# A change to a kernel

A Trainium2 kernel in raw Bass. Each change is traced through the code before it is run; then its result is given, and at the end why.

## The inputs

From the reference program:

~~~python
D_MODEL = 1024
BATCH = 1
SEQ = 1024
DEPTH = 1
D_MIX = D_MODEL
SB_HEAD_DIM = 64
D_SB = D_MIX // 2
SB_HEADS = D_SB // SB_HEAD_DIM
BLOCK_Q = 128
D_LRU = D_MIX // 4
LRU_BLOCKS = 4
LRU_BLOCK = D_LRU // LRU_BLOCKS
LRU_CONV_WIDTH = 4
LRU_C = 8.0
D_CONF = D_MIX // 4
CONF_CONV_WIDTH = 31
D_IN = 3 * D_SB + 2 * D_LRU + 2 * D_CONF
N_GROUPS = 4
EXPERTS_PER_GROUP = 8
N_EXPERTS = N_GROUPS * EXPERTS_PER_GROUP
TOP_K_FINE = 2
D_EXPERT = D_MODEL // 2
MOE_BLOCK = 256
EPS = 1e-6
DEPTH_2 = 2
GRID_W = 64
CTX_LEN = 256
DEEPNORM_ALPHA = (2 * DEPTH_2) ** 0.25
DEEPNORM_BETA = (8 * DEPTH_2) ** -0.25
LN_EPS = 1e-6
N_EVEN = (DEPTH_2 + 1) // 2
N_ODD = DEPTH_2 // 2
GLA_HEADS = 4
GLA_DK = 64
GLA_DV = 128
GLA_QK_W = GLA_HEADS * GLA_DK
GLA_V_W = GLA_HEADS * GLA_DV
GLA_GATE_RANK = 16
GLA_TAU = 16.0
GLA_CHUNK = 64
MLA_HEADS = 8
MLA_NOPE = 64
MLA_ROPE = 32
MLA_V = 64
MLA_Q_RANK = 256
MLA_KV_RANK = 128
MLA_V_W = MLA_HEADS * MLA_V
MLA_SCALE = (MLA_NOPE + MLA_ROPE) ** -0.5
def setup_inputs(seed=0):
    out = dict(first_inputs(seed))
    for name, value in second_inputs(seed + 1).items():
        if name != "x":
            out[name + "_2"] = value
    return out
def setup_inputs(seed=0):
    import zlib
    import numpy as np
    out = dict(_drawn_inputs(seed))
    spreads = {}
    factors = {'k_norm_g': 2.785,
     'lru_ba': 8.0,
     'lru_bx': 6.201,
     'conf_ln_b': 4.255,
     'conf_pw_b': 2.903,
     'ctx_2': 8.0,
     'c_ctx_2': 4.153,
     'ada_b_2': 5.148,
     'gla_b_2': 8.0,
     'gla_norm_g_2': 8.0,
     'mla_q_norm_g_2': 8.0,
     'mla_w_uq_2': 6.905,
     'mla_kv_norm_g_2': 8.0,
     'sgu_b_2': 4.841}
    for name, (base, spread) in spreads.items():
        noise = np.random.default_rng([zlib.crc32(name.encode()), seed]).standard_normal(out[name].shape)
        drawn = base * np.exp(spread * noise) if base else spread * noise
        out[name] = jnp.asarray(drawn.astype(out[name].dtype))
    for name, factor in factors.items():
        out[name] = (out[name] * factor).astype(out[name].dtype)
    return out
~~~

## The kernel

This version passes the check below. Parts that the changes do not touch are left out, as marked.

~~~python
from contextlib import ExitStack
import concourse.bass as bass
from concourse import mybir
F32 = mybir.dt.float32
F32R = mybir.dt.float32r
I32 = mybir.dt.int32
U32 = mybir.dt.uint32
ALU = mybir.AluOpType
ACT = mybir.ActivationFunctionType
AX = mybir.AxisListType.X
ADD, SUB, MUL, MAX, MIN = ALU.add, ALU.subtract, ALU.mult, ALU.max, ALU.min
EPS = 1e-6
# ... lines 13 to 16 left out
    def up(self, *key):
        self.n += self.step
        assert not Signal.settled or self.count[key] == self.n, (self.sem, key)
        self.count[key] = self.n
        return self.sem, self.step
    def at(self, *key):
        return self.sem, self.count[key] if Signal.settled else self.count.get(key, 0)
# ... lines 24 to 26 left out
    def up(self, *key):
        return self.base.up(self.stage, *key)
    def at(self, *key):
        return self.base.at(self.stage, *key)
# ... lines 31 to 42 left out
    def wait_ge(self, sem, value):
        if value > self.had.get(id(sem), 0):
            self.had[id(sem)] = value
            self.e.wait_ge(sem, value)
    def then(self, ins, sig, *key):
        ins.then_inc(*sig.up(*key))
        self.wait_ge(*sig.at(*key))
class Ring:
    def __init__(self, banks):
        self.banks, self.bank, self.before, self.empty = banks, {}, {}, {}
        self.start()
    def start(self):
        self.at, self.held = {}, {}
    def take(self, key, order):
        n = self.at.get(order, 0)
        self.at[order] = n + 1
        return self.take_bank(key, order[n % len(order)])
    def take_bank(self, key, b):
        self.bank[key] = b
        self.before[key] = self.held.get(b)
        self.held[b] = key
        return self.banks[b]
    def ps(self, *key):
        return self.banks[self.bank[key]]
    def emptied(self, *key):
        return self.empty.get(self.before[key], [])
    def frees(self, key, *counts):
        self.empty[key] = list(counts)
# ... lines 71 to 73 left out
T = 1024
NT = 8
D = 1024
# ... lines 77 to 90 left out
    same = (s // 64) == (t // 64)
# ... lines 92 to 122 left out
def build(nc, A, out):
    constants_at = {}
    at = 0
# ... lines 126 to 132 left out
    with ctx:
        MEM = ctx.enter_context(nc.sbuf_tensor("mem", [128, 401 * K4 // 2], F32))
        mem_at = nc.sbuf_base - 401 * K4 * 2
        CS = ctx.enter_context(nc.sbuf_tensor("cst", [128, NC - 256], F32))
        SM = ctx.enter_context(nc.sbuf_tensor("small", [128, 552], F32))
        PSM = ctx.enter_context(nc.psum_tensor("psm", [128, 8, 512], F32))
        PB = Ring([PSM[:, i, :] for i in range(8)])
# ... lines 140 to 146 left out
        def mem(kb, shape, p=128):
            n = 1
            for s in shape:
                n *= s
            o = round(kb * K4)
            ap = MEM[0:p, o:o + n]
            if len(shape) == 2:
                ap = ap.rearrange("p (a b) -> p a b", a=shape[0])
            if len(shape) == 3:
                ap = ap.rearrange("p (a b c) -> p a b c", a=shape[0], b=shape[1])
            return ap
# ... lines 158 to 163 left out
        def cst(name):
            o, n = constants_at[name]
            return CS[:, o:o + n]
# ... lines 167 to 172 left out
        def mm(p, o, l, r, start, stop):
            return p.e.matmul(o, l, r, start=start, stop=stop, skip_group_check=True)
# ... lines 175 to 179 left out
        def take(p, *key, order=ALL):
            ps = PB.take(key, order)
            for count in PB.emptied(*key):
                p.wait_ge(*count)
            return ps
        def take_bank(p, b, *key):
            ps = PB.take_bank(key, b)
            for count in PB.emptied(*key):
                p.wait_ge(*count)
            return ps
# ... lines 190 to 196 left out
        def rsqrt(p, o, src, n, s, *key):
            p.then(p.e.activation(o, src, ACT.Ln, scale=1.0 / n, bias=epsc[0:o.shape[0], 0:1]), s, "ln", *key)
            return p.e.activation(o, o, ACT.Exp, scale=-0.5)
        X = mem(0, [NT, D])
# ... lines 201 to 242 left out
            def frees(self, i, count):
                self.free[i] = count
# ... lines 245 to 263 left out
        slot_in = {kb: load(f"slot{kb}_in") for kb in (64, 72, 80, 88, 96, 104, 112, 128, 144, 147, 160)}
        def piece(kb, src, col, n=256):
# ... lines 266 to 276 left out
        mv = small(16)
        mvv = mv.rearrange("p (t k) -> p t k", k=2)
        rs8 = small(8)
        nb8 = small(8)
        sq8 = small(8)
        def bn_row(p, s, i, src, arrived=None):
# ... lines 283 to 287 left out
            p.e.bn_aggr(mvv[:, i, :], b).then_inc(*s.up("mv", i))
        class Turned:
# ... lines 290 to 310 left out
            def mean_square_vector(self, p, q=None):
                a, b = self.part(q)[0], self.part(q)[-1] + 1
                p.wait_ge(*self.dve.at("mv", b - 1))
                if not self.center:
                    p.then(p.e.tensor_tensor(sq8[:, a:b], mvv[:, a:b, 0], mvv[:, a:b, 0], MUL), self.dve, "sq", q)
                    p.e.tensor_tensor(sq8[:, a:b], sq8[:, a:b], mvv[:, a:b, 1], ADD).then_inc(*self.dve.up("ms", q))
            def stats_scalar(self, p, q=None):
                a, b = self.part(q)[0], self.part(q)[-1] + 1
                if not self.center:
                    p.wait_ge(*self.dve.at("ms", q))
                    src = sq8[:, a:b]
                else:
                    p.wait_ge(*self.dve.at("mv", b - 1))
                    src = mvv[:, a:b, 1]
                rsqrt(p, rs8[:, a:b], src, 1, self.act, "rs", q).then_inc(*self.act.up("rs", q))
            def center_vector(self, p, q=None):
                a, b = self.part(q)[0], self.part(q)[-1] + 1
                p.wait_ge(*self.act.at("rs", q))
                p.e.scalar_tensor_tensor(nb8[:, a:b], mvv[:, a:b, 0], -1.0, rs8[:, a:b], MUL, MUL).then_inc(*self.dve.up("nb", q))
            def norm_vector(self, p, q=None):
                if self.center:
                    p.wait_ge(*self.dve.at("nb", q))
                p.wait_ge(*self.act.at("rs", q))
# ... lines 334 to 340 left out
            def norm_scalar(self, p, q=None):
                if self.center:
                    p.wait_ge(*self.dve.at("nb", q))
                p.wait_ge(*self.act.at("rs", q))
# ... lines 345 to 402 left out
        XRP = mem(160, [2, 1027])
# ... lines 404 to 549 left out
        def qk_tail_tensor(p, k):
            ps = take(p, "qs", k, order=SB_ if k < 14 else LB_)
            p.wait_ge(*in_act.at("sq", k))
            mm(p, ps[:, :], cst("bd64"), sqb[k % 4], True, True).then_inc(*in_pe.up("qs", k))
        SPLIT_AT = {1: 5, 5: 6, 9: 7, 13: 8, 14: 9}
        def project_scalar(p, lru, conf):
# ... lines 556 to 578 left out
            for k, (e, half) in enumerate(QKT):
# ... lines 580 to 582 left out
                p.e.activation(sqb[k % 4], PB.ps("qk", k), ACT.Square).then_inc(*in_act.up("sq", k))
# ... lines 584 to 600 left out
        def qk_tail_scalar(p, k):
# ... lines 602 to 604 left out
            rsqrt(p, rb[k % 2], PB.ps("qs", k), 64, in_act, "r", k).then_inc(*in_act.up("r", k))
# ... lines 606 to 673 left out
        def lru_scalar(p):
# ... lines 675 to 680 left out
            for j in range(2):
                LT = XRP[:, j, 0:1024]
# ... lines 683 to 709 left out
                p.e.activation(LT, LT, ACT.Exp, scale=0.5).then_inc(*lru_act.up("root", j))
                for _ in range(4):
                    yield
        def lru_vector(p):
# ... lines 714 to 729 left out
            for j in range(2):
                LT = XRP[:, j, 0:1024]
                for _ in range(5):
                    yield
                for half in range(2):
                    s0 = slice(512 * half, 512 * half + 512)
                    p.wait_ge(*lru_act.at("2t", j, half))
                    p.e.tensor_tensor(LT[:, s0], LT[:, s0], LTM, SUB).then_inc(*lru_dve.up("one", j, half))
# ... lines 738 to 752 left out
        def conf_tensor(p):
# ... lines 754 to 760 left out
            for half in range(2):
                p.wait_ge(*conf_act.at("sq", half, 1))
# ... lines 763 to 765 left out
                s0 = slice(512 * half, 512 * half + 512)
                p.wait_ge(*conf_dve.at("silu", half, 1))
                p.wait_ge(*pw_in.at())
                for j in range(2):
                    cb = take(p, "cw", half, j, order=AZ)
                    mm(p, cb[:, :], pw[:, 0, 128 * j:128 * j + 128], CA[:, 0, s0], True, False)
                    mm(p, cb[:, :], pw[:, 1, 128 * j:128 * j + 128], CA[:, 1, s0], False, True).then_inc(*conf_pe.up("pw", half, j))
# ... lines 773 to 775 left out
        def conf_scalar(p):
            for _ in range(62):
                yield
            for half in range(2):
                s0 = slice(512 * half, 512 * half + 512)
                for j in range(2):
# ... lines 782 to 784 left out
                    p.e.activation(CQ[:, j, :], CA[:, j, s0], ACT.Square).then_inc(*conf_act.up("sq", half, j))
# ... lines 786 to 790 left out
                rsqrt(p, CR, PB.ps("cs", half), 256, conf_act, "r", half).then_inc(*conf_act.up("r", half))
                PB.frees(("cs", half), conf_act.at("ln", "r", half))
                for j in range(2):
                    p.wait_ge(*conf_dve.at("ln", half, j))
                    p.e.activation(CQ[:, j, :], CA[:, j, s0], ACT.Sigmoid).then_inc(*conf_act.up("e", half, j))
# ... lines 796 to 804 left out
        def conf_vector(p):
# ... lines 806 to 818 left out
            for half in range(2):
                s0 = slice(512 * half, 512 * half + 512)
# ... lines 821 to 826 left out
            for half in range(2):
                s0 = slice(512 * half, 512 * half + 512)
# ... lines 829 to 833 left out
                for j in range(2):
                    p.wait_ge(*conf_act.at("e", half, j))
                    p.e.tensor_tensor(CA[:, j, s0], CA[:, j, s0], CQ[:, j, :], MUL).then_inc(*conf_dve.up("silu", half, j))
# ... lines 837 to 858 left out
        wo_act, wo_dve, wo_pe = [Later(x, "wo") for x in (at_act, at_dve, at_pe)]
        def attention_sync(p):
# ... lines 861 to 864 left out
            for i in range(NT):
                if i == 6:
                    p.wait_ge(*wo_dve.at(1))
                p.e.dma_start(X[:, i, :], xs[:, i, :]).then_inc(*x_in[i].up("again"))
# ... lines 869 to 898 left out
                        out_sums_tensor(p, 0, t, take_bank(p, (7, 0)[t], "on", 0, t))
        def keys_tensor(p, s):
            hp, qt = ITEMS[s]
            n = 128 * qt + 128
            for c in range(1 + qt // 4):
# ... lines 904 to 907 left out
                for h in range(2):
                    q0 = 64 * h
# ... lines 910 to 957 left out
        def attention_scalar(p, conf):
# ... lines 959 to 961 left out
            p.e.activation(STEP[:, 383:384], cst("ident")[:, 127:128], ACT.Copy).then_inc(*at_act.up("step"))
# ... lines 963 to 1026 left out
        def left_vector(p, s):
# ... lines 1028 to 1031 left out
            for h in range(2):
                keep = KP[s % 3][:, h, 0:n][:, ::-1]
                p.e.tensor_tensor_scan(keep, keep, zero.broadcast_to([128, n]), 1.0, MUL, ADD).then_inc(*at_dve.up("left", s, h))
# ... lines 1035 to 1048 left out
        NSQ = [mem(kb, [512]) for kb in (TB, TB + 2, TB + 4, TB + 6, 144, 146, 148, 150)]
        NR = [mem(kb, [512]) for kb in (152, 154, 156, 158, 152, 154)]
        YH = [rounded(48 + 4 * j, 1024) for j in range(8)]
# ... lines 1052 to 1057 stand in the diff
        def out_sums_tensor(p, half, t, ps):
            j0, j1 = GROUPS[t]
            for j in range(j0, j1):
                p.wait_ge(*on_act.at("sq", half, j))
                last = mm(p, ps[:, :], cst("ones"), NSQ[j], j == j0, j == j1 - 1)
            last.then_inc(*on_pe.up("sum", half, t))
        def attention_read(p):
            p.wait_ge(*at_pe.at("pv", N_AT // 2 - 1))
        def out_squares_scalar(p, half, t):
            j0, j1 = GROUPS[t]
            if half:
                p.wait_ge(*on_pe.at("sum", 0, t))
            for j in range(j0, j1):
                p.e.activation(NSQ[j], yt(j)[:, 512 * half:512 * half + 512], ACT.Square).then_inc(*on_act.up("sq", half, j))
# ... lines 1072 to 1077 left out
        def out_rsqrt(p, half, t):
            j0, j1 = GROUPS[t]
            p.wait_ge(*on_pe.at("sum", half, t))
            rsqrt(p, NR[3 * half + t], PB.ps("on", half, t), 128 * (j1 - j0), on_act, half, t).then_inc(*on_act.up("r", half, t))
# ... lines 1082 to 1089 left out
        def out_lo_vector(p, half, t):
            s0 = slice(512 * half, 512 * half + 512)
            j0, j1 = GROUPS[t]
            for j in range(j0, j1):
                p.wait_ge(*on_act.at("hi", half, j))
                p.e.tensor_tensor(YL[j][:, s0], yt(j)[:, s0], YH[j][:, s0].bitcast(F32), SUB).then_inc(*on_dve.up("lo", half, j))
        def w_out_part(p, i, q, js, ps, first, end):
            for j in js:
                last = mm3(p, ps[:, :], Y2, WO2_, j, slice(128 * i, 128 * i + 128), slice(512 * q, 512 * q + 512),
                           first and j == js[0], end and j == js[-1])
            if end:
                last.then_inc(*wo_pe.up(i, q))
        def w_out_tensor(p):
            own, mixed = (4, 5, 6, 7), (0, 1, 2, 3)
            p.wait_ge(*wo_dve.at(7))
            for i in range(3):
                for q in range(2):
                    ps = take(p, "wo", i, q)
                    for j in own:
                        p.wait_ge(*on_dve.at("lo", 0, j))
                        w_out_part(p, i, q, (j,), ps, j == own[0], False)
                    if i == 0 and q == 0:
                        out_sums_tensor(p, 0, 2, take(p, "on", 0, 2))
            p.wait_ge(*wo_dve.at(3))
            p.wait_ge(*on_dve.at("lo", 0, 3))
            for i in range(3):
                for q in range(2):
                    w_out_part(p, i, q, mixed, PB.ps("wo", i, q), False, True)
                if i == 0:
                    for t in range(3):
                        out_sums_tensor(p, 1, t, take(p, "on", 1, t))
# ... lines 1121 to 1127 stand in the diff
                out_hi_scalar(p, 0, t)
            p.wait_ge(*at_dve.at("y", N_AT // 2 - 1))
            out_squares_scalar(p, 0, 2)
# ... lines 1131 to 1141 left out
        def w_out_vector(p):
# ... lines 1143 to 1151 left out
            for i in range(NT):
                p.wait_ge(*x_in[i].at("again"))
                for q in range(2):
                    s_ = slice(512 * q, 512 * q + 512)
                    p.wait_ge(*wo_pe.at(i, q))
                    p.e.tensor_tensor(X[:, i, s_], PB.ps("wo", i, q), X[:, i, s_], ADD).then_inc(*wo_dve.up("x", i, q))
                    PB.frees(("wo", i, q), wo_dve.at("x", i, q))
                if i == 0:
                    for t in range(3):
                        out_rows_vector(p, 1, t)
                    for t in range(3):
# ... lines 1163 to 1175 stand in the diff
            p.e.dma_start(cnd[:, 0:8], A["c_2"][0].rearrange("(p c) -> p c", c=8)).then_inc(*cond_in.up("c"))
            p.e.dma_start(cnd[:, 8:16], A["c_ctx_2"].rearrange("(p c) -> p c", c=8)).then_inc(*cond_in.up("all"))
            p.wait_ge(*on_pe.at("sum", 1, 2))
            p.e.memset(SCP, 0.0).then_inc(*ada_pool_.up("zero"))
        def ada_silu(p):
            p.wait_ge(*cond_in.at("all"))
# ... lines 1182 to 1195 stand in the diff
                    if a < b:
                        p.e.dma_start(dst[:, a - n0:b - n0],
                                      A["ada_w_2"][l].rearrange("(p c) n -> p c n", c=8)[:, 2 * k + h, a - 3072 * l:b - 3072 * l]
                                      ).then_inc(*ada_slot(i).up("ada", i, h, l))
# ... lines 1200 to 1210 stand in the diff
                ada_fetch(p, i)
        def ada_tensor(p, i0, i1):
            for i in range(i0, i1):
                g, k = i // 4, i % 4
                ps = take_bank(p, 5 + g, "ada", g) if k == 0 else PB.ps("ada", g)
                if k == 0:
                    p.wait_ge(*ada_act.at("silu"))
# ... lines 1218 to 1224 stand in the diff
                        last = mm(p, ps[32 * j:32 * j + 32, :], SCP[:, 2 * k + h, :], mem(ADA_AT[i][h], [2048])[:, 512 * j:512 * j + 512],
                                  False, k == 3 and h == 1)
# ... lines 1227 to 1232 stand in the diff
                n = 4 * g + j
# ... lines 1234 to 1310 stand in the diff
            for s in shape:
                n *= s
# ... lines 1313 to 1316 left out
        L = tmp(8, 36)
        LC, LF = L[:, :, 0:4], L[:, :, 4:36]
        i4 = cst("iota")[:, 0:4].unsqueeze(1).broadcast_to([128, 8, 4])
        i32_ = cst("iota")[:, 0:32].unsqueeze(1).broadcast_to([128, 8, 32])
# ... lines 1321 to 1338 left out
        def onehot(p, o, i, v, n, iota, idx, *key):
            p.then(p.e.tensor_tensor(o, i, bcast(v, n), ALU.is_equal), rt_dve, "eq", *key)
            p.then(p.e.tensor_scalar(o, o, -64.0, 64.0, MUL, ADD), rt_dve, "far", *key)
            p.then(p.e.tensor_tensor(o, o, iota, ADD), rt_dve, "at", *key)
            p.then(p.e.tensor_reduce(idx, o, AX, MIN), rt_dve, "first", *key)
# ... lines 1344 to 1347 left out
            p.then(p.e.tensor_scalar(o, o, 12582912.0, None, SUB), rt_dve, "whole", *key)
        def router_vector(p):
            e = p.e
            p.wait_ge(*n2_pe.at("tokens"))
            for q in range(2):
                last = e.tensor_copy(L[:, 4 * q:4 * q + 4, :], PB.ps("tokens", q)[:, 0:144].rearrange("p (a b) -> p a b", a=4))
            p.then(last, rt_dve, "logits")
            for q in range(2):
                PB.frees(("tokens", q), rt_dve.at("logits"))
            p.then(e.tensor_reduce(mc, LC, AX, MAX), rt_dve, "mc")
            e.tensor_tensor(ec, LC, bcast(mc, 4), SUB).then_inc(*rt_dve.up("ec"))
# ... lines 1359 to 1362 left out
            p.then(e.tensor_copy(mask.rearrange("p a (g e) -> p a g e", g=4), oc.unsqueeze(3).broadcast_to([128, 8, 4, 8])),
# ... lines 1364 to 1400 left out
            p.then(e.scalar_tensor_tensor(OV, PO, -float(CAP), CAPS.unsqueeze(1).broadcast_to([128, 8, 32]), ADD, ALU.is_ge), rt_dve, "over")
            p.then(e.tensor_tensor(OV, OV, BO.unsqueeze(1).broadcast_to([128, 8, 32]), MUL), rt_dve, "moved")
            p.then(e.tensor_tensor(PO, PO, OV, ADD), rt_dve, "slot")
            p.then(e.scalar_tensor_tensor(PO, RANK.unsqueeze(1).broadcast_to([128, 8, 32]), 128.0, PO, MUL, ADD), rt_dve, "place")
            for k, o in enumerate((o1, o2)):
                p.then(e.tensor_tensor(OV, PO, o, MUL), rt_dve, "of", k)
# ... lines 1407 to 1410 left out
            p.then(e.tensor_tensor(RH, cst("iota")[:, 0:NBLK].unsqueeze(1).broadcast_to([128, 16, NBLK]),
                                   BLK.unsqueeze(2).broadcast_to([128, 16, NBLK]), ALU.is_equal), rt_dve, "in block")
            e.tensor_tensor(RH, RH, cst("row").unsqueeze(2).broadcast_to([128, 16, NBLK]), MUL).then_inc(*rt_dve.up("row in block"))
            p.wait_ge(*rt_dve.at("slot in block"))
            for i in range(4):
                s_ = slice(4 * i, 4 * i + 4)
                e.tensor_tensor(SL[:, s_, :], cst("iota").unsqueeze(1).broadcast_to([128, 4, 128]),
                                SLOT[:, s_].unsqueeze(2).broadcast_to([128, 4, 128]), ALU.is_equal).then_inc(*rt_dve.up("in slot", i))
            io15 = cst("iota")[:, 0:15].unsqueeze(2).broadcast_to([128, 15, 32])
            p.then(e.tensor_tensor(EB, NVI.unsqueeze(1).broadcast_to([128, 15, 32]), io15, ALU.is_le), rt_dve, "eb")
# ... lines 1421 to 1442 left out
            p.then(e.tensor_reduce(SPARE, RIVAL, AX, ADD), rt_dve, "order")
# ... lines 1444 to 1448 left out
            p.then(p.e.scalar_tensor_tensor(ROW, ps, -1.0, ROW, ADD, ADD), rt_dve, "row")
# ... lines 1450 to 1462 left out
        def router_tensor(p):
            ps = take(p, "pos", order=FEW)
# ... lines 1465 to 1468 left out
            ps = take(p, "tot", order=FEW)
            p.wait_ge(*rt_dve.at("tot"))
            mm(p, ps[:, 0:32], cst("ones"), TOT, True, True).then_inc(*rt_pe.up("tot"))
        def table_tensor(p):
            ps = take(p, "tab", order=FEW)
# ... lines 1474 to 1478 left out
        def rows_pool(p):
            p.wait_ge(*n2_dve.at("h", 7))
# ... lines 1481 to 1500 left out
        for n, (nm, c, w) in turns:
            if n < NMB:
                for q in range(2):
                    for m, rank in enumerate(BLOCKS[n]):
# ... lines 1505 to 1509 left out
        WE = Pieces("experts", pieces, slot_in)
# ... lines 1511 to 1520 left out
        y_out = [load("y0_out"), load("y1_out")]
        moe_pe, moe_act, moe_dve, moe_pool = sig("moe_pe"), sig("moe_act"), sig("moe_dve"), sig("moe_pool")
# ... lines 1523 to 1530 stand in the diff
                if rank not in whose:
                    p.wait_ge(*rt_dve.at("experts in order"))
# ... lines 1533 to 1538 left out
                WE.fetch(p, i, *first.get(i, []), found=found)
# ... lines 1540 to 1544 left out
        def gather(p, n):
# ... lines 1546 to 1549 left out
            p.e.indirect_dma_start(out=XGB[k], out_offset=None, in_=h2d,
                                   in_offset=bass.IndirectOffsetOnAxis(ap=TAB[:, BLOCK_AT[n]:BLOCK_AT[n] + 1].bitcast(U32), axis=0),
                                   bounds_check=T - 1, oob_is_err=False).then_inc(*rows_in[k].up(n))
        def scatter(p, n):
# ... lines 1554 to 1556 left out
            p.e.indirect_dma_start(out=y2d, out_offset=bass.IndirectOffsetOnAxis(ap=TROW[:, BLOCK_AT[n]:BLOCK_AT[n] + 1].bitcast(U32), axis=0),
                                   in_=YBE[k], in_offset=None, bounds_check=2 * T - 1, oob_is_err=False).then_inc(*y_out[k].up(n))
        def experts_pool(p):
            p.wait_ge(*rt_dve.at("tab"))
            p.wait_ge(*h2_out.at(3))
            p.wait_ge(*h2_rest_out.at(7))
            gather(p, 0)
            p.wait_ge(*ada_pe.at(11))
# ... lines 1565 to 1586 left out
        def turn_tensor(p, n):
            k = n % 2
            p.wait_ge(*rows_in[k].at(n))
            for q in range(2):
                ps = take_bank(p, q, "x", n, q)
                for c in range(4):
                    last = p.e.transpose(ps[:, 128 * c:128 * c + 128], XGB[k][:, 4 * q + c::8], cst("ident"))
# ... lines 1594 to 1600 left out
        def block_products(p, n, ps, x, xf, mine, c, s_, first, end):
# ... lines 1602 to 1795 left out
        def overflow_pool(p):
            for k in range(2):
                p.e.memset(XGO[k], 0.0).then_inc(*ov_pool.up(k))
            for b in range(NOV):
# ... lines 1800 to 1803 left out
                p.e.indirect_dma_start(out=XGO[k], out_offset=None, in_=h2d,
                                       in_offset=bass.IndirectOffsetOnAxis(ap=TAB[:, NMB + b:NMB + b + 1].bitcast(U32), axis=0),
                                       bounds_check=T - 1, oob_is_err=False).then_inc(*ov_rows[k].up(b))
# ... lines 1807 to 1809 left out
        def overflow_scatter(p, b):
# ... lines 1811 to 1813 left out
            p.e.indirect_dma_start(out=y2d, out_offset=bass.IndirectOffsetOnAxis(ap=TROW[:, NMB + b:NMB + b + 1].bitcast(U32), axis=0),
                                   in_=YBE[k], in_offset=None, bounds_check=2 * T - 1, oob_is_err=False).then_inc(*ov_y[k].up(b))
# ... lines 1816 to 1895 left out
        def moves_pool(p, tiles_):
            for i in tiles_:
                p.e.tensor_copy(XC[i], X[:, i, :]).then_inc(*moe_pool.up("moved", i))
# ... lines 1899 to 2065 left out
        def values_by_chunks(p, tiles_, w, nrm, group, order, then=None):
# ... lines 2067 to 2134 left out
        def latents_tensor(p):
            for t, (src, gain, nj, o, n, k) in enumerate(LATENTS):
                yield
                ps = take(p, "lat", t)
                for j in range(nj):
                    p.wait_ge(*ln_act.at("sq", k + j))
# ... lines 2141 to 2143 left out
        def latents_scalar(p):
# ... lines 2145 to 2151 left out
            for t, (src, gain, nj, o, n, k) in enumerate(LATENTS):
                for j in range(nj):
                    if t >= 3:
                        p.wait_ge(*ln_pe.at(t - 2))
                    p.e.activation(MSQ[(k + j) % 4][:, 0:n], src[:, j, o:o + n], ACT.Square).then_inc(*ln_act.up("sq", k + j))
# ... lines 2157 to 2160 left out
                rsqrt(p, MR[t % 2][:, 0:n], PB.ps("lat", t)[:, 0:n], 128 * nj, ln_act, t).then_inc(*ln_act.up("r", t))
# ... lines 2162 to 2623 left out
            p.e.tensor_copy(SS[:, state_order(k)[0], :], PB.ps("s0", u)[:, 0:128]).then_inc(*gl_dve.up("s", u, 0))
# ... lines 2625 to 2639 left out
        def gla_norm_vector(p, tau, heads):
            for n_ in heads:
                h, s0 = 2 * tau + n_ // 2, slice(512 * (n_ % 2), 512 * (n_ % 2) + 512)
# ... lines 2643 to 2671 left out
        ROPES = [(g_, half) for g_ in range(2) for half in range(2)]
# ... lines 2673 to 2768 left out
                    p.e.activation(MV[:, a, :], PB.ps("mv", a), ACT.Copy).then_inc(*up_act.up("mv", a))
# ... lines 2770 to 2778 left out
        def turned_queries_scalar(p, a, b):
            k, s0 = ROPES.index((a, b)), slice(512 * b, 512 * b + 512)
            p.wait_ge(*up_dve.at("qr", k))
            for q in (1, 3):
                p.e.activation(QT[64:96, 4 * a + q, s0], RQ[k % 2][32 * q:32 * q + 32, :], ACT.Copy).then_inc(*up_act.up("qt", k, q))
        def up_vector(p):
            gla_read(p)
            p.wait_ge(*rope_in.at())
            for half in range(2):
                s0 = slice(512 * half, 512 * half + 512)
# ... lines 2789 to 2793 left out
                p.e.tensor_tensor(RT1[64:96, :], PB.ps("kr", half)[64:96, :], ROP[64:96, 1, s0], MUL).then_inc(*up_dve.up("krs", half))
# ... lines 2795 to 2798 left out
            for name, a, b in UP:
# ... lines 2800 to 2809 left out
                elif name == "rope":
                    k, s0 = ROPES.index((a, b)), slice(512 * b, 512 * b + 512)
                    p.wait_ge(*up_pe.at("qp", k))
                    p.wait_ge(*(up_dve.at("qr", k - 1) if k else up_dve.at("kr", 1)))
                    p.e.tensor_tensor(RT1, PB.ps("qp", k), ROP[:, 1, s0], MUL).then_inc(*up_dve.up("qs", k))
# ... lines 2815 to 2818 left out
                    p.e.tensor_copy(QT[64:96, 4 * a + 2, s0], RQ[k % 2][64:96, :]).then_inc(*up_dve.up("qt", k))
# ... lines 2820 to 2838 left out
        def up_done(p):
            p.wait_ge(*up_pe.at("mv", 9))
            p.wait_ge(*up_act.at("mv", 9))
# ... lines 2842 to 2881 left out
        def ones_scalar(p, n):
            P, hd = divmod(n, 2)
            p.e.activation(KHI[P][hd][96:97, :], cst("ones")[96:97, 0:1].broadcast_to([1, 1280]), ACT.Copy).then_inc(*ml_act.up("ones", P, hd))
# ... lines 2885 to 2981 left out
        def scores_of_pair(p, t):
            hp, half, i = STEPS[t]
            P, s0, k0 = hp % 2, slice(512 * half, 512 * half + 512), slice(128 * i, 128 * i + 128)
            for hd in range(2):
# ... lines 2986 to 2993 left out
                mm(p, ps[:, :], KLO[h][0:96, k0], QHI[P][hd][0:96, s0], False, True).then_inc(*ml_pe.up("s", t, hd))
# ... lines 2995 to 3006 left out
        def values_tensor(p, t):
# ... lines 3008 to 3011 left out
            p.wait_ge(*up_act.at("mv", 9))
# ... lines 3013 to 3019 left out
        def sums_tensor(p, t):
# ... lines 3021 to 3023 left out
            ps = PB.ps("sum", hp, half)
# ... lines 3025 to 3031 left out
            last.then_inc(*ml_pe.up("sum", t))
        def latent_scalar(p):
            p.wait_ge(*up_pe.at("mv", 9))
            for t in range(len(STEPS) + 6):
# ... lines 3036 to 3047 left out
                if 0 <= t - 5 < 80 and STEPS[t - 5][2] == 9:
                    hp, half, i = STEPS[t - 5]
                    p.wait_ge(*ml_pe.at("sum", t - 5))
                    if hp + half:
                        p.wait_ge(*ml_dve.at("o", *((hp, 0) if half else (hp - 1, 1))))
                    p.then(p.e.activation(RSUM, PB.ps("sum", hp, half), ACT.Ln), ml_act, "ln", hp, half)
# ... lines 3054 to 3068 left out
        def latent_pool(p):
            up_done(p)
            for t, (hp, half, i) in enumerate(STEPS[:-1]):
                if i % 5:
# ... lines 3073 to 3077 left out
                    if i % 5 == 1:
                        if g == 15:
                            p.wait_ge(*ml_dve.at("y", 2, 1))
                        elif g >= 2:
                            p.wait_ge(*ml_pe.at("sum", 5 * g - 6))
# ... lines 3083 to 3087 left out
        class Post:
# ... lines 3089 to 3105 left out
            def rows_sync(self, p):
                l = self.layer
                p.wait_ge(*ada_out.at(11))
                p.e.dma_start(self.G, ada_d[l, 0:1, 2048:3072].broadcast_to([128, 1024])).then_inc(*self.rows_in[0].up())
                p.e.dma_start(self.P1, A["post_ln_g_2"][l:l + 1, :].broadcast_to([128, 1024])).then_inc(*self.rows_in[1].up())
                p.e.dma_start(self.P2, A["post_ln_b_2"][l:l + 1, :].broadcast_to([128, 1024])).then_inc(*self.rows_in[2].up())
# ... lines 3112 to 3155 left out
            def scalar(self, p, beside=lambda i: None):
                for i in range(NT):
                    p.wait_ge(*self.dve.at("mv", i))
                    rsqrt(p, rs8[:, i:i + 1], mvv[:, i, 1:2], 1, self.act, i).then_inc(*self.act.up("r", i))
# ... lines 3160 to 3167 left out
            def vector(self, p, beside=lambda i: None):
                self.before(p)
                p.wait_ge(*self.rows_in[0].at())
                for i in range(NT):
# ... lines 3172 to 3184 left out
                    p.e.scalar_tensor_tensor(nb8[:, i:i + 1], mvv[:, i, 0:1], -1.0, rs8[:, i:i + 1], MUL, MUL).then_inc(*self.dve.up("nb", i))
# ... lines 3186 to 3207 left out
        def latent_done(p):
            p.wait_ge(*ml_dve.at("y", 3, 1))
            p.wait_ge(*ml_pe.at("pv", 79))
            p.wait_ge(*ml_pe.at("sum", 79))
# ... lines 3212 to 3246 left out
        def odd_sync(p):
            for i in range(NT):
# ... lines 3249 to 3253 left out
                p.e.dma_start(x3d[i], X[:, i, :]).then_inc(*x_in[i].up("kept again"))
            p.wait_ge(*nO.pe.at(0, 7))
            p.e.dma_start(DFC, A["k_small"][:, NC - 256:NC]).then_inc(*dfc_in.up())
            p.e.dma_start(SGUB, A["sgu_b_2"].rearrange("a g t -> a (g t)").broadcast_to([128, 512])).then_inc(*sgub_in.up())
# ... lines 3258 to 3331 left out
        def odd_scalar(p):
# ... lines 3333 to 3351 left out
            for n, (name, j0) in enumerate(CHANNELS):
                if n == 4:
                    p.wait_ge(*od_dve.at("mv", 31))
                    rsqrt(p, VR, VMV[:, :, 1], 1, od_act, "v").then_inc(*od_act.up("vr"))
# ... lines 3356 to 3416 left out
        def odd_vector(p):
# ... lines 3418 to 3429 left out
            for i in range(8):
                p.wait_ge(*od_act.at("v", i))
                for g_ in range(4):
                    n_ = 4 * i + g_
                    p.then(p.e.bn_stats(VST[:, n_, :], VT[:, i, 128 * g_:128 * g_ + 128]), od_dve, "bn", n_)
                    p.e.bn_aggr(VMV[:, n_, :], VST[:, n_, :]).then_inc(*od_dve.up("mv", n_))
# ... lines 3436 to 3493 left out
        def spatial_vector(p):
            p.wait_ge(*sgub_in.at())
            for g_ in range(4):
                for half in range(2):
                    k = 2 * g_ + half
                    u = UT[:, g_, half_of(half)]
                    bb = SGUB[:, 128 * g_:128 * g_ + 128].unsqueeze(1).broadcast_to([128, 4, 128])
# ... lines 3501 to 3530 left out
        def out_sync(p):
# ... lines 3532 to 3537 left out
            p.wait_ge(*h2_out.at(3))
            p.wait_ge(*h2_rest_out.at(7))
# ... lines 3540 to 3557 left out
        def tensor(e):
# ... lines 3559 to 3561 left out
            project_tensor(p, lru_tensor(p), conf)
            attention_tensor(p, conf)
# ... lines 3564 to 3572 stand in the diff
            even_tensor(p, latents_tensor(p))
            gla_tensor(p)
# ... lines 3575 to 3637 left out
        for engine in (tensor, scalar, vector, gpsimd, sync):
# ... lines 3639 to 3665 left out
~~~

## The check

Each version is built for the chip and then run in the instruction-level simulator with its race detector on. The run must end, and the outputs must be finite and agree with the reference within bounds. A version can fail by a data race, a semaphore race, a deadlock, NaN or inf, wrong values, a read of memory that it has not written, or a refusal by the build. The simulator fills memory that was never written with NaN and refuses most reads of bytes that still belong to an earlier tile.

## Change 1, to the kernel above

~~~diff
--- before.py
+++ after.py
@@ -1052,6 +1052,7 @@
         YL = [rounded(32 + 4 * j if j < 4 else 152.25 + 4 * j, 1024) for j in range(8)]
         Y2, WO2_ = Two(YH, YL), Two(WH, WL)
         GROUPS = ((4, 6), (6, 8), (0, 4))
+        WOB = (0, 1, 2, 3)
         on_pe, on_act, on_dve = sig("on_pe"), sig("on_act"), sig("on_dve")
         def yt(j):
             return YT[:, j, :] if j < 4 else YB[:, j - 4, :] if j < 6 else YC[:, j - 6, :]
@@ -1121,7 +1122,13 @@
             for i in range(3, NT):
                 p.wait_ge(*on_dve.at("lo", i // 4, 3))
                 for q in range(2):
-                    w_out_part(p, i, q, own + mixed, take(p, "wo", i, q), True, True)
+                    w_out_part(p, i, q, own + mixed, take(p, "wo", i, q, order=WOB), True, True)
+                if i == 3:
+                    ada_tensor(p, 0, 1)
+                elif i == 4:
+                    ada_tensor(p, 1, 2)
+                elif i == 5:
+                    rows_turned_tensor(p, 0, (4, 6))
         def w_out_scalar(p):
             attention_read(p)
             for t in range(2):
@@ -1163,13 +1170,19 @@
                         out_lo_vector(p, 1, t)
                 p.wait_ge(*wo_dve.at("x", i, 1))
                 bn_row(p, n2_dve, i, X[:, i, :])
+                for g, (a, b) in enumerate(ROWS):
+                    if i == b - 1:
+                        rows_square_vector(p, g)
+                        if g == 1:
+                            rows_turned_vector(p, 0)
+                        rows_scaled_vector(p, g)
         ada_d = nc.dram_tensor("ada_d", [2, 2, 3072], F32).ap()
         cnd = small(16)
         SCP = mem(192.5, [8, 32])
-        BIA = mem(193.5, [512], p=12)
+        BIA = mem(193.5, [256], p=24)
         ARW = [mem(kb, [512]) for kb in (32, 51.5, 53.5)]
-        ADA_AT = [(144, 152), (184.5, 104), (64, 72), (80, 88), (160, 168), (112, 120), (184.5, 176), (64, 72), (80, 88), (160, 168), (112, 120),
-                  (184.5, 176)]
+        ADA_AT = [(184.5, 104), (144, 152), (64, 72), (80, 88), (160, 168), (112, 120), (176, 96), (64, 72), (80, 88), (160, 168), (112, 120), (176, 96)]
+        ADA_AFTER = {7: 2, 8: 3, 9: 4, 10: 5, 11: 6}
         cond_in, bias_in, ada_out = load("cond_in"), load("ada_bias_in"), load("ada_out")
         ada_pe, ada_act, ada_pool_ = sig("ada_pe"), sig("ada_act"), sig("ada_pool")
         def ada_pool(p):
@@ -1182,14 +1195,13 @@
             p.wait_ge(*ada_pool_.at("zero"))
             p.e.activation(SCP[:, :, 0:2], cnd.rearrange("p (m c) -> p c m", m=2), ACT.Silu).then_inc(*ada_act.up("silu"))
         def ada_slot(i):
-            return slot_in[{184.5: 104}.get(ADA_AT[i][0], ADA_AT[i][0])]
+            return slot_in[{184.5: 104, 176: 96}.get(ADA_AT[i][0], ADA_AT[i][0])]
         def ada_fetch(p, i):
             g, k = i // 4, i % 4
-            if i >= 5:
-                p.wait_ge(*ada_pe.at(i - 5))
-            if i == 5:
-                p.wait_ge(*n2_pe.at("t", 0, 7))
-                p.wait_ge(*h2_out.at(3))
+            if i in ADA_AFTER:
+                p.wait_ge(*ada_pe.at(ADA_AFTER[i]))
+            elif i >= 2:
+                p.wait_ge(*wo_pe.at(7, 1))
             for h in range(2):
                 dst, n0 = mem(ADA_AT[i][h], [2048]), 2048 * g
                 for l, (a, b) in enumerate(((n0, min(n0 + 2048, 3072)), (max(n0, 3072), n0 + 2048))):
@@ -1200,11 +1212,11 @@
         def ada_landed(i):
             return ada_slot(i).at("ada", i, 1, 0 if i < 4 else 1)
         def ada_sync(p):
+            p.wait_ge(*on_pe.at("sum", 1, 2))
+            p.e.dma_start(BIA, A["ada_b_2"].rearrange("l (h n) -> (l h) n", n=256)).then_inc(*bias_in.up())
+            ada_fetch(p, 0)
             p.wait_ge(*on_dve.at("y", 1, 3))
-            ada_fetch(p, 0)
-            p.wait_ge(*on_pe.at("sum", 1, 2))
             ada_fetch(p, 1)
-            p.e.dma_start(BIA, A["ada_b_2"].rearrange("l (h n) -> (l h) n", n=512)).then_inc(*bias_in.up())
             p.e.dma_start(G2R, A["norm2_g"].broadcast_to([128, 1024])).then_inc(*g2_in.up())
             norm2_sync(p)
             for i in range(2, 12):
@@ -1218,7 +1230,9 @@
                     p.wait_ge(*bias_in.at())
                     for j in range(4):
                         n = 4 * g + j
-                        mm(p, ps[32 * j:32 * j + 32, :], cst("ident")[0:12, n:n + 1].broadcast_to([12, 32]), BIA, True, False)
+                        for v in range(2):
+                            mm(p, ps[32 * j:32 * j + 32, 256 * v:256 * v + 256],
+                               cst("ident")[0:24, 2 * n + v:2 * n + v + 1].broadcast_to([24, 32]), BIA, v == 0, False)
                 p.wait_ge(*ada_landed(i))
                 for h in range(2):
                     for j in range(4):
@@ -1227,6 +1241,7 @@
                 last.then_inc(*ada_pe.up(i))
         def ada_rows(p, g):
             p.wait_ge(*ada_pe.at(4 * g + 3))
+            p.wait_ge(*wo_pe.at(7, 1))
             p.then(p.e.activation(ARW[g], PB.ps("ada", g), ACT.Copy), ada_act, "rows", g)
             PB.frees(("ada", g), ada_act.at("rows", g))
             for j in range(4):
@@ -1234,77 +1249,104 @@
                 p.e.dma_start(ada_d[n // 6, :, 512 * (n % 6):512 * (n % 6) + 512], ARW[g][32 * j:32 * j + 2, :]).then_inc(*ada_out.up(n))
         h2d = nc.dram_tensor("h2d", [T, D], F32).ap()
         y2d = nc.dram_tensor("y2d", [2 * T, D], F32).ap()
-        H2T = mem(128, [8, T])
-        WR = mem(33, [8, 36])
+        H2T = [mem(kb, [8, 512]) for kb in (144, 128)]
+        WR = mem(194.5, [8, 36])
         G2R = mem(196, [1024])
-        H2 = [mem(kb, [D]) for kb in (112, 116, 120, 124, 96, 100, 104, 108)]
+        H2 = [mem(kb, [D]) for kb in (184.5, 188.5, 104, 108)] * 2
+        ROWS = ((0, 4), (4, 6), (6, 7), (7, 8))
         LT = mem(60, [512])
         FEW = (0, 1, 2, 3, 4)
         wr_in, g2_in, h2_out, h2_rest_out = load("wr_in"), load("g2_in"), load("h2_out"), load("h2_rest_out")
         n2_pe, n2_act, n2_dve = sig("n2_pe"), sig("n2_act"), sig("n2_dve")
         def norm2_sync(p):
-            p.wait_ge(*wo_pe.at(7, 1))
             p.e.dma_start(WR[:, :, 0:4], A["router_coarse"][0].rearrange("(p c) g -> p c g", c=8)).then_inc(*wr_in.up("c"))
             p.e.dma_start(WR[:, :, 4:36], A["router_fine"][0].rearrange("(p c) g -> p c g", c=8)).then_inc(*wr_in.up("all"))
+        def rows_square_vector(p, g):
+            a, b = ROWS[g]
+            p.wait_ge(*n2_dve.at("mv", b - 1))
+            p.then(p.e.tensor_tensor(sq8[:, a:b], mvv[:, a:b, 0], mvv[:, a:b, 0], MUL), n2_dve, "sq", g)
+            p.e.tensor_tensor(sq8[:, a:b], sq8[:, a:b], mvv[:, a:b, 1], ADD).then_inc(*n2_dve.up("ms", g))
+        def rows_scaled_vector(p, g):
+            a, b = ROWS[g]
+            p.wait_ge(*n2_act.at("rs", g))
+            p.wait_ge(*g2_in.at())
+            if g == 0:
+                p.wait_ge(*ada_pe.at(0))
+            else:
+                p.wait_ge(*n2_pe.at("t", 0, 7))
+                p.wait_ge(*h2_out.at(3))
+            for i in range(a, b):
+                p.e.scalar_tensor_tensor(H2[i], X[:, i, :], rs8[:, i:i + 1], G2R, MUL, MUL).then_inc(*n2_dve.up("h", i))
+        def rows_turned_vector(p, q):
+            for c in range(1, 8, 2):
+                p.wait_ge(*n2_pe.at("t", q, c))
+                p.wait_ge(*(wo_pe.at(7, 1) if q else ada_pe.at(1)))
+                p.e.tensor_copy(H2T[q][:, c, :], PB.ps("h2", q, c)).then_inc(*n2_dve.up("t", q, c))
+                PB.frees(("h2", q, c), n2_dve.at("t", q, c))
         def norm2_vector(p):
-            p.wait_ge(*n2_dve.at("mv", 7))
-            p.then(p.e.tensor_tensor(sq8, mvv[:, :, 0], mvv[:, :, 0], MUL), n2_dve, "sq")
-            p.e.tensor_tensor(sq8, sq8, mvv[:, :, 1], ADD).then_inc(*n2_dve.up("ms"))
-            p.wait_ge(*n2_act.at("rs"))
-            p.wait_ge(*g2_in.at())
-            for q in range(2):
-                for j in range(4):
-                    i = 4 * q + j
-                    if i == 6:
-                        p.wait_ge(*ada_pe.at(1))
-                    p.e.scalar_tensor_tensor(H2[i], X[:, i, :], rs8[:, i:i + 1], G2R, MUL, MUL).then_inc(*n2_dve.up("h", i))
-                for c in range(1, 8, 2):
-                    p.wait_ge(*n2_pe.at("t", q, c))
-                    p.e.tensor_copy(H2T[:, c, 512 * q:512 * q + 512], PB.ps("h2", q, c)).then_inc(*n2_dve.up("t", q, c))
-                    PB.frees(("h2", q, c), n2_dve.at("t", q, c))
+            rows_turned_vector(p, 1)
+        def rows_turned_scalar(p, q):
+            for c in range(0, 8, 2):
+                p.wait_ge(*n2_pe.at("t", q, c))
+                p.wait_ge(*(wo_pe.at(7, 1) if q else ada_pe.at(1)))
+                p.e.activation(H2T[q][:, c, :], PB.ps("h2", q, c), ACT.Copy).then_inc(*n2_act.up("t", q, c))
+                PB.frees(("h2", q, c), n2_act.at("t", q, c))
+        def rows_root_scalar(p, g):
+            a, b = ROWS[g]
+            p.wait_ge(*n2_dve.at("ms", g))
+            rsqrt(p, rs8[:, a:b], sq8[:, a:b], 1, n2_act, "rs", g).then_inc(*n2_act.up("rs", g))
+        def rows_out_scalar(p, g):
+            for i in range(*ROWS[g]):
+                p.wait_ge(*n2_dve.at("h", i))
+                p.e.dma_start(h2d[128 * i:128 * i + 128, :], H2[i]).then_inc(*(h2_rest_out if g else h2_out).up(i))
         def norm2_scalar(p):
             ada_silu(p)
             p.e.preload_act_table_set(LN_EXP)
-            p.wait_ge(*n2_dve.at("ms"))
-            rsqrt(p, rs8, sq8, 1, n2_act, "rs").then_inc(*n2_act.up("rs"))
-            for q in range(2):
+            rows_root_scalar(p, 0)
+            rows_out_scalar(p, 0)
+            rows_root_scalar(p, 1)
+            rows_turned_scalar(p, 0)
+            rows_out_scalar(p, 1)
+            rows_root_scalar(p, 2)
+            rows_out_scalar(p, 2)
+            rows_root_scalar(p, 3)
+            rows_out_scalar(p, 3)
+            logits_scalar(p, 0)
+            rows_turned_scalar(p, 1)
+            logits_scalar(p, 1)
+            PB.frees(("logits",), n2_act.at("logits", 1))
+        def logits_scalar(p, q):
+            s0 = slice(256 * q, 256 * q + 256)
+            p.wait_ge(*n2_pe.at("logits", q))
+            p.e.activation(LT[0:36, s0], PB.ps("logits")[0:36, s0], ACT.Copy)
+            p.e.activation(LT[64:100, s0], PB.ps("logits")[64:100, s0], ACT.Copy).then_inc(*n2_act.up("logits", q))
+        def rows_turned_tensor(p, q, order):
+            for c in range(8):
+                ps = take(p, "h2", q, c, order=order)
                 for j in range(4):
-                    i = 4 * q + j
-                    p.wait_ge(*n2_dve.at("h", i))
-                    p.e.dma_start(h2d[128 * i:128 * i + 128, :], H2[i]).then_inc(*(h2_rest_out if q else h2_out).up(i))
-                for c in range(0, 8, 2):
-                    p.wait_ge(*n2_pe.at("t", q, c))
-                    p.e.activation(H2T[:, c, 512 * q:512 * q + 512], PB.ps("h2", q, c), ACT.Copy).then_inc(*n2_act.up("t", q, c))
-                    PB.frees(("h2", q, c), n2_act.at("t", q, c))
-            p.wait_ge(*n2_pe.at("logits"))
-            p.e.activation(LT[0:36, :], PB.ps("logits")[0:36, :], ACT.Copy)
-            p.e.activation(LT[64:100, :], PB.ps("logits")[64:100, :], ACT.Copy).then_inc(*n2_act.up("logits"))
-            PB.frees(("logits",), n2_act.at("logits"))
-        def norm2_tensor(p):
-            ada_tensor(p, 0, 2)
-            for q in range(2):
-                for c in range(8):
-                    ps = take(p, "h2", q, c, order=FEW)
-                    for j in range(4):
-                        p.wait_ge(*n2_dve.at("h", 4 * q + j))
-                        last = p.e.transpose(ps[:, 128 * j:128 * j + 128], H2[4 * q + j][:, c::8], cst("ident"))
-                    last.then_inc(*n2_pe.up("t", q, c))
-                ada_tensor(p, 2 + q, 3 + q)
-            ps = take(p, "logits", order=FEW)
+                    p.wait_ge(*n2_dve.at("h", 4 * q + j))
+                    last = p.e.transpose(ps[:, 128 * j:128 * j + 128], H2[4 * q + j][:, c::8], cst("ident"))
+                last.then_inc(*n2_pe.up("t", q, c))
+        def logits_tensor(p, q):
+            ps = PB.ps("logits") if q else take_bank(p, 7, "logits")
             p.wait_ge(*wr_in.at("all"))
             for c in range(8):
-                for q in range(2):
-                    p.wait_ge(*(n2_dve if c % 2 else n2_act).at("t", q, c))
-                    last = mm(p, ps[64 * q:64 * q + 36, :], WR[:, c, :], H2T[:, c, 512 * q:512 * q + 512], c == 0, c == 7)
-            last.then_inc(*n2_pe.up("logits"))
-            p.wait_ge(*n2_act.at("logits"))
+                p.wait_ge(*(n2_dve if c % 2 else n2_act).at("t", q, c))
+                for r in range(2):
+                    last = mm(p, ps[64 * r:64 * r + 36, 256 * q:256 * q + 256], WR[:, c, :], H2T[q][:, c, 256 * r:256 * r + 256],
+                              c == 0, c == 7)
+            last.then_inc(*n2_pe.up("logits", q))
+        def norm2_tensor(p):
+            logits_tensor(p, 0)
+            rows_turned_tensor(p, 1, FEW)
+            logits_tensor(p, 1)
             for i in range(NT):
-                q0 = 64 * (i // 4)
-                ps = PB.ps("tokens", i // 4) if i % 4 else take(p, "tokens", i // 4, order=FEW)
-                last = p.e.transpose(ps[:, 36 * (i % 4):36 * (i % 4) + 36], LT[q0:q0 + 36, 128 * (i % 4):128 * (i % 4) + 128],
-                                     cst("ident")[q0:q0 + 36, q0:q0 + 36])
+                q, r, o = i // 4, 64 * (i % 4 // 2), 256 * (i // 4) + 128 * (i % 2)
+                p.wait_ge(*n2_act.at("logits", q))
+                ps = PB.ps("tokens", q) if i % 4 else take(p, "tokens", q, order=FEW)
+                last = p.e.transpose(ps[:, 36 * (i % 4):36 * (i % 4) + 36], LT[r:r + 36, o:o + 128], cst("ident")[r:r + 36, r:r + 36])
             last.then_inc(*n2_pe.up("tokens"))
-            ada_tensor(p, 4, 8)
+            ada_tensor(p, 2, 9)
         rt_at = [34.5]
         def tmp(*shape):
             n = 1
@@ -1523,8 +1565,7 @@
         def cols(parts, n):
             return [x[:, 128 * c:128 * c + 128] for x in parts for c in range(n)]
         def experts_sync(p):
-            first = {0: [n2_pe.at("t", 1, 7), h2_rest_out.at(7)], 1: [ada_pe.at(7)], 2: [ada_pe.at(8)],
-                     3: [ada_pe.at(10)], 4: [n2_pe.at("logits")], 5: [n2_pe.at("logits")], 6: [ada_pe.at(9)]}
+            first = {0: [ada_pe.at(11), h2_rest_out.at(7), n2_pe.at("t", 1, 7)], 1: [ada_pe.at(7)], 2: [ada_pe.at(8)], 3: [ada_pe.at(10)], 4: [n2_pe.at("logits", 1)], 5: [n2_pe.at("logits", 1)], 6: [ada_pe.at(9)]}
             whose = {r: r for r in range(HEADS)}
             for i in range(len(pieces)):
                 nm, c, rows_, rank, n = source[i]
@@ -3564,9 +3605,9 @@
             w_out_tensor(p)
             norm2_tensor(p)
             router_tensor(p)
-            ada_tensor(p, 8, 10)
+            ada_tensor(p, 9, 11)
             table_tensor(p)
-            ada_tensor(p, 10, 12)
+            ada_tensor(p, 11, 12)
             experts_tensor(p)
             context_tensor(p)
             overflow(p, "tensor", overflow_tensor)
~~~

### Trace

**Step 1: hunks in order.**
- Adds `WOB` = banks 0..3.
- `w_out_tensor`, i = 3..7, takes from `WOB`. It also runs ada 0 after i=3, ada 1 after i=4, and the transposes of rows 0..3 on banks 4 and 6 after i=5.
- `w_out_vector` runs square, turn and scale work for `ROWS` when i = 3, 5, 6, 7.
- `BIA` becomes [24, 256]. `ADA_AT` is permuted and `ADA_AFTER` is added.
- `ada_slot` maps 176 to slot 96. `ada_fetch` waits are replaced. `ada_sync` is reordered.
- Bias goes in by two matmuls per quadrant. `ada_rows` gains `wo_pe.at(7, 1)`.
- `H2T` splits into 144 and 128, `WR` moves to 194.5, and `H2` becomes four buffers used twice.
- norm2 is split per row group. Logits go to bank 7 in two column halves.
- `experts_sync` waits change. The tensor order becomes 2..8, 9..10, 11.

**Step 2: PSUM banks in the w_out loop.** `WOB` gives i=3: 0,1; i=4: 2,3; i=5: 0,1; i=6: 2,3; i=7: 0,1. Each `take` waits for the earlier holder's frees. ada g=0 holds bank 5 from i=3 on. Could another take land on 5 while it accumulates? Later orders are `WOB`, (4, 6), `FEW` (0..4), bank 7 for logits and bank 6 for ada g=1. None names 5.

**Step 3: does the new interleaving deadlock?** Tensor at i=3 runs `ada_tensor(p, 0, 1)`, which needs silu, bias and slot 104.
- Scalar runs `ada_silu` first in `norm2_scalar`. Its pool memset needs `on_pe.at("sum", 1, 2)`, issued by tensor back at i=0.
- Sync waits only for that sum before bias and fetch 0. Fetch 1, `G2R` and `WR` follow `on_dve.at("y", 1, 3)`, which belongs to the half-1 work placed at vector i=0. None of these needs a late matmul.
- Vector i=3: g=0 squares, waits for "rs" 0, `g2_in` and `ada_pe.at(0)`, then writes "h" 0..3.
- Tensor i=5 transposes: c=0 bank 4, c=1 bank 6, c=2 bank 4 after scalar frees ("h2",0,0).
- Scalar reaches that after `rows_root_scalar(p, 1)`, which needs "ms" 1. Vector issues that at i=5 before `rows_turned_vector(p, 0)`, and needs only `wo_pe.at(5, 1)`, issued before the transposes.
- Vector then scales rows 4, 5 after "rs" 1, t(0,7) and `h2_out.at(3)`. Scalar queued those outputs before root 1.
- Last trip, i=7: the banks of i=5 were released before vector blocked, so tensor proceeds. Groups 2 and 3 follow the same order on scalar. No cycle appears.

**Step 4: H2 reuse.** Tiles 0..3 sit at 184.5, 188.5, 104, 108, exactly ada 0's two 8 KiB halves. The write waits `ada_pe.at(0)`. Tiles 4..7 overwrite the same bytes. PE readers are covered by `n2_pe.at("t", 0, 7)`, and the DMA readers by the full count `h2_out.at(3)` of four transfers. The Trainium skill's DMA page says only the full count shows that all transfers finished. Both waits precede row 4; rows 6 and 7 come later on the same queue.

**Step 5: H2T.** H2T[0] covers 144..160, ada 1's tile; both evacuators wait `ada_pe.at(1)`. H2T[1] covers 128..144 and waits `wo_pe.at(7, 1)`, the last w_out read. Fetch 1 into 144/152 follows y(1,3), past the norm scratch `NSQ` and `NR` there.

**Step 6: ADA slots.** Reuse pairs are 7 on 2, 8 on 3, 9 on 4, 10 on 5, 11 on 6, matching `ADA_AFTER` exactly. Fetches 2..6 wait `wo_pe.at(7, 1)`. `YL` ends at 184.25 and ada 6's half is 176..184, so that wait covers it. Slot 96 exists in `slot_in`. Fetch 5 drops its H2 waits: 112..128 holds no H2 tile now. Tensor consumes 2..8 before router work, and sync needs `ada_pe` 2..6 only: no loop.

**Step 7: small buffers.** `BIA` is 1024 B at 193.5..194.5. `WR` is 8*36*4 = 1152 B, 194.5..195.625. `G2R` starts at 196 and ends at 200, within 200.5. Only 195.5..195.625 is new beyond the old BIA bytes, though WR spans 128 partitions. The earlier tenants are in lines left out; no printed line conflicts.

**Step 8: bias values.** Rows of 256: 12 per layer, so chunk n of 512 is rows 2n and 2n+1, and the last is 23. With v=0 the start clears bank × quadrant j. With v=1 there is no start, its bits are clear, and it overwrites, as the skill's PSUM page describes. The SCP products then add over all 512 columns.

**Step 9: logits in bank 7.** Do the groups clear one another? Within q, r=0 writes quadrants 0,1 and r=1 writes 2,3. The start of q=1 clears bits of q=0's finished columns, not data. Does scalar read q=0 while tensor writes q=1? The first q=1 matmul waits n2_act t(1,0), issued after `logits_scalar(p, 0)` on ScalarE's strict FIFO queue. That closes the collision. `PB.frees(("logits",), ...)` names logits 1 before ada g=2 takes bank 7.

**Step 10: token mapping.** i=0: r=0, o=0. i=3: r=64, o=128. i=6: r=64, o=256. i=7: r=64, o=384. In half q, partitions 64r hold tokens 256r..256r+255 at columns 256q, so each tile matches. `LT` at 60 overlaps YH[3], but it is written after logits 0, itself after w_out.

**Step 11: expert pieces.** Ada 11 now holds 96..104 and H2 held 104..112. Piece 0 waits `ada_pe.at(11)`, the rest outputs and t(1,7). Pieces 4 and 5 wait logits 1. Does delaying piece 0 block ada 11? Fetch 11 is in `ada_sync`, and tensor reaches 11 after the table. The printed router code waits for no expert weight. The piece-to-slot table is left out; the waits are consistent with 96, 64, 80, 112, 128, 144, 160.

**Step 12: ada_rows.** ARW[0] at 32 overlaps YL[0]; early completion of ada 0..3 is guarded by the added `wo_pe.at(7, 1)`.

**Step 13: weighing.** No fault was found. The riskiest access is the q=1 logits write into bank 7 beside scalar's q=0 read, closed by the wait on n2_act t(1,0). Next is H2 reuse, closed by t(0,7) and `h2_out.at(3)`. Remaining doubt lies in unseen tenants of 195.5..195.625 and of expert slots. The version is expected to pass.

Verdict before the run: it passes the check (chance of passing: 82 in 100).

### Result

The version failed with a data race.

~~~text
PsumBankConflict: PSUM bank conflict (core 0): PE WRITE(psm) and the earlier PE WRITE(psm) both use PSUM bank 4, partitions 0-31, and nothing orders them: the earlier instruction is PE instruction #2210 and engine PE is only synchronized with PE instructions through #2192. PSUM collision: two Tensor Engine matmuls from different row tiles (stationary operands at SBUF partitions 0 and 64, tiling mode 64x128) write the same PSUM bank quadrant (partitions 0-127 and 0-127) without ordering. The PE array runs different row tiles of one tiling mode concurrently; on trn2 this is NRT error 1004 (PSUM_COLLISION) at 4 or more fp32 columns per matmul and silently wrong sums at 1-2 columns.
Prior Instruction I-2734 :  PE Matmult out=[dt.float32@psm_set+2084:[[4096, 128], [1, 36]]] in=[dt.float32@cst_set:[[1328, 36], [1, 36]], dt.float32@mem_set+15488:[[51328, 36], [1, 128]]] start_tensor_calc=True stop_tensor_calc=True is_transpose=True tile_size=(64, 128) tile_position=(0, 0) 
Current Instruction I-2735 :  PE Matmult out=[dt.float32@psm_set+2120:[[4096, 128], [1, 36]]] in=[dt.float32@cst_set+85056:[[1328, 36], [1, 36]], dt.float32@mem_set+3300352:[[51328, 36], [1, 128]]] start_tensor_calc=True stop_tensor_calc=True is_transpose=True tile_size=(64, 128) tile_position=(64, 0) 
~~~

## Trying a fix

The message names two PE transposes into bank 4, both stopping inside one bank: I-2734 writes at psm offset 2084, I-2735 at 2120. With 512 words a bank these are columns 36 and 72 of bank 4, so i=1 and i=2 of `norm2_tensor`, both in `PB.ps("tokens", 0)`. The new `r = 64 * (i % 4 // 2)` puts i=1 at row 0 and i=2 at row 64 of `LT` and of `ident`, which gives two row tiles with one target bank and only queue order between them. Tiles 5 and 6 repeat it in `("tokens", 1)`. Each bank needs one row tile. The source is the logits layout, split over `r` inside each half. Placing half q wholly at partitions 64q suits the banks of `router_vector`, which then needs no edit.

~~~diff
--- before.py
+++ after.py
@@ -1317,8 +1317,7 @@
             PB.frees(("logits",), n2_act.at("logits", 1))
         def logits_scalar(p, q):
-            s0 = slice(256 * q, 256 * q + 256)
+            r0 = slice(64 * q, 64 * q + 36)
             p.wait_ge(*n2_pe.at("logits", q))
-            p.e.activation(LT[0:36, s0], PB.ps("logits")[0:36, s0], ACT.Copy)
-            p.e.activation(LT[64:100, s0], PB.ps("logits")[64:100, s0], ACT.Copy).then_inc(*n2_act.up("logits", q))
+            p.e.activation(LT[r0, :], PB.ps("logits")[r0, :], ACT.Copy).then_inc(*n2_act.up("logits", q))
         def rows_turned_tensor(p, q, order):
             for c in range(8):
@@ -1333,7 +1332,5 @@
             for c in range(8):
                 p.wait_ge(*(n2_dve if c % 2 else n2_act).at("t", q, c))
-                for r in range(2):
-                    last = mm(p, ps[64 * r:64 * r + 36, 256 * q:256 * q + 256], WR[:, c, :], H2T[q][:, c, 256 * r:256 * r + 256],
-                              c == 0, c == 7)
+                last = mm(p, ps[64 * q:64 * q + 36, :], WR[:, c, :], H2T[q][:, c, :], c == 0, c == 7)
             last.then_inc(*n2_pe.up("logits", q))
         def norm2_tensor(p):
@@ -1342,5 +1339,5 @@
             logits_tensor(p, 1)
             for i in range(NT):
-                q, r, o = i // 4, 64 * (i % 4 // 2), 256 * (i // 4) + 128 * (i % 2)
+                q, r, o = i // 4, 64 * (i // 4), 128 * (i % 4)
                 p.wait_ge(*n2_act.at("logits", q))
                 ps = PB.ps("tokens", q) if i % 4 else take(p, "tokens", q, order=FEW)
~~~

Tiles 0..3 now read row 0 into `("tokens", 0)` and tiles 4..7 read row 64 into `("tokens", 1)`, a different bank, so no bank sees two row tiles. Each logits half fills 512 columns of one bank, on quadrants of its own; its start flag cannot reach the other half. Signal names and counts stay. Half 0 is still computed before the second rows are turned. The main risk is a later fault that this one hid, in the moved `ADA_AT` or expert slots. Chance of passing: 83 in 100.

The patched version passed the check.

The run confirms that tiles 0..3 and 4..7, each on one row tile and one bank, clear the conflict; the patched version was not run on a chip. It cures the fault without added waits. It gives up the change's split of each logits half over two column tiles, but keeps the early first half. "Each bank needs one row tile" is too strict: an order between the two row tiles would also do.

## Why change 1 failed

The deciding rule is in the message and in the Trainium skill's PSUM page: different row tiles may not write one bank at the same time, and software must order them. The wait on `n2_act.at("logits", q)` is a ScalarE count already met for i = 0, so it orders nothing within the PE pair. Before the change, `q0 = 64 * (i // 4)` beside `PB.ps("tokens", i // 4)` tied each bank to one row tile. These writes have 36 columns, so a chip is exposed (not run there).

The trace in hindsight. Step 10 went wrong. It worked out "i=0: r=0, o=0. i=3: r=64, o=128" and ended "so each tile matches", testing only which token lands where. It did not ask which PE row tile each transpose uses, or which bank it writes. The contraction runs over `LT[r:r + 36, ...]`, so r picks the row tile, and `PB.ps("tokens", q) if i % 4` keeps four tiles in one bank.

Step 9 examined quadrants for the logits products, whose operands start at partition 0 and whose outputs at 0 and 64 are different column tiles; that closure stands. It did not carry the check to the transposes that follow, which write all 128 partitions. Step 13 therefore ranked another PSUM access as riskiest and stated that no fault was found.

Step 1 also called `ADA_AT` permuted: entries 0 and 1 are swapped, but `(184.5, 176)` becomes `(176, 96)`, which brings in slot 96. Steps 6 and 11 used the new table correctly, so this slip did not cause the failure.

Step 12 credited the added `wo_pe.at(7, 1)` with guarding an early completion of ada 0..3. Only ada 0 and 1 run early. `ada_rows` for g = 0 already waits for `ada_pe.at(3)`, and ada 3 is issued by `norm2_tensor` after all of `w_out_tensor`, so `ARW[0]` was safe without the added wait. This did not cause the failure either.

To carry over. When a change regroups small-K matmuls or transposes, list for each the start partition of its operands and its output bank. Two different row tiles of one tiling mode in one bank × quadrant need an order between them or separate banks, even on the one TensorE queue.
